# A change to a kernel

A Trainium2 kernel in Tile. Each change is traced through the code before it is run; then its result is given, and at the end why.

## The inputs

From the reference program:

~~~python
D_MODEL = 2048
BATCH = 1
SEQ = 256
DEPTH = 2
GRID_W = 64
CTX_LEN = 256
D_MIX = D_MODEL
D_CONV = D_MIX // 4
D_ATTN = D_MIX // 2
D_POOL = D_MIX // 4
N_HEADS = 8
V_DIM = D_ATTN // N_HEADS
QK_DIM = V_DIM // 2
ATTN_SCALE = QK_DIM ** -0.5
Q_BLOCK = 128
CONV_W = 3
POOL_WINDOWS = (2, 4, 8, 16)
N_POOL_GROUPS = 4
POOL_GROUP = D_POOL // N_POOL_GROUPS
ROPE_THETA = 10000.0
LN_EPS = 1e-5
RMS_EPS = 1e-5
DEEPNORM_ALPHA = (2 * DEPTH) ** 0.25
DEEPNORM_BETA = (8 * DEPTH) ** -0.25
SPLIT_SIZES = (D_CONV, D_CONV, D_CONV, D_CONV, D_ATTN, D_ATTN, D_ATTN, D_ATTN, D_POOL, D_POOL)
SPLIT_POINTS = tuple(int(s) for s in np.cumsum(SPLIT_SIZES)[:-1])
D_IN = sum(SPLIT_SIZES)
ATT_K_OFF = 4 * D_CONV + D_ATTN
ATT_V_END = 4 * D_CONV + 3 * D_ATTN
DEPTH_2 = 1
HEAD_DIM = 128
N_HEADS_MOBA = D_MODEL // (2 * HEAD_DIM)
N_HEADS_FOX = D_MODEL // (2 * HEAD_DIM)
MOBA_WIDTH = N_HEADS_MOBA * HEAD_DIM
FOX_WIDTH = N_HEADS_FOX * HEAD_DIM
MOBA_BLOCK = 256
MOBA_TOPK = 3
def setup_inputs(seed=0):
    out = dict(first_inputs(seed))
    for name, value in second_inputs(seed + 1).items():
        if name != "x":
            out[name + "_2"] = value
    return out
def setup_inputs(seed=0):
    import zlib
    import numpy as np
    out = dict(_drawn_inputs(seed))
    spreads = {}
    factors = {'ctx': 2.933,
     'b_mod': 5.718,
     'lam_q1': 8.0,
     'lam_k1': 8.0,
     'lam_q2': 8.0,
     'lam_k2': 8.0,
     'subln_g': 8.0,
     'pool_scale': 8.0,
     'norm_mix_g_2': 5.645,
     'norm_mlp_g_2': 3.241,
     'norm_final_g_2': 2.764}
    for name, (base, spread) in spreads.items():
        noise = np.random.default_rng([zlib.crc32(name.encode()), seed]).standard_normal(out[name].shape)
        drawn = base * np.exp(spread * noise) if base else spread * noise
        out[name] = __import__('jax').numpy.asarray(drawn.astype(out[name].dtype))
    for name, factor in factors.items():
        out[name] = (out[name] * factor).astype(out[name].dtype)
    return out
~~~

## The kernel

This version passes the check below. Parts that the changes do not touch are left out, as marked.

~~~python
import math
from collections import deque
from contextlib import ExitStack
import numpy as np
import concourse.bass as bass
import concourse.tile as tile
from concourse import mybir
from concourse.masks import make_identity
from concourse._compat import with_exitstack
F32 = mybir.dt.float32
F32R = mybir.dt.float32r
AF = mybir.ActivationFunctionType
ALU = mybir.AluOpType
AX = mybir.AxisListType
PSUM = bass.MemoryType.PSUM
P = 128
D = 2048
KT = D // P
T = 256
NH = 8
ALPHA = 4.0 ** 0.25
LN_EPS = 1e-5
RMS_EPS = 1e-5
RMS_EPS_2 = 1e-6
QK_SCALE = 64.0 ** -0.5
HD_SCALE = 128.0 ** -0.5
LAM_INIT = [0.8 - 0.6 * math.exp(-0.3 * l) for l in range(2)]
WINDOWS = (2, 4, 8, 16)
NEG = -1.0e30
SWAP16 = [(i + 16) % 32 for i in range(32)]
CHUNK = 2
JS = 1
N_SIDE = (3, 6, 2, 2)
LOOKAHEAD = 2
SM = {}
_o = 0
for _n, _w in (("c", 32), ("bm", 64), ("cw", 24), ("sg", 2), ("ps", 8), ("lng", 16), ("lnb", 16),
               ("nmg", 16), ("nlg", 16), ("bf", 1)):
    SM[_n] = (_o, _o + _w)
    _o += _w
SM_W = _o
CS = {}
_o = 0
for _n, _w in (("sel2", 2), ("rc", 256), ("rs", 256), ("al", 512), ("fm", 512), ("hs", 1024)):
    CS[_n] = (_o, _o + _w)
    _o += _w
CS_W = _o
CS_1 = CS["al"][0]
@with_exitstack
def tile_two_blocks(ctx: ExitStack, tc: tile.TileContext, a: dict, out: bass.AP):
    nc = tc.nc
    pool = lambda name, bufs, **kw: ctx.enter_context(tc.tile_pool(name=name, bufs=bufs, **kw))
    cst = pool("cst", 1)
    p_wr = pool("wr", 3)
    p_wh = pool("wh", 3)
    p_wl = pool("wl", 3)
    p_ah = pool("ah", 4)
    p_al = pool("al", 4)
    p32 = pool("p32", 20)
    p_pp = pool("pp", 4)
# ... lines 61 to 67 left out
    ps_ax = pool("psax", 3, space=PSUM)
    dram = pool("dram", 1, space=bass.MemoryType.DRAM)
    mm = nc.tensor.matmul
    V, S, G = nc.vector, nc.scalar, nc.gpsimd
    def t32():
        return p32.tile([P, 512], F32, tag="p32", name="p32")
    def tmp(w=512):
        return p_tmp.tile([P, 512], F32, tag="tmp", name="tmp")[:, :w]
    def acc():
        return ps_mm.tile([P, 512], F32, tag="mm", name="acc")
    def aux():
        return ps_ax.tile([P, 512], F32, tag="ax", name="aux")
    def qs_tile():
        return p_qs.tile([P, 544], F32, tag="qs", name="qs")
    def small(w):
        return p_sm.tile([P, 16], F32, tag="small", name="small", bufs=24)[:, :w]
    sm = cst.tile([P, SM_W], F32, name="sm")
    S.dma_start(sm, a["sm"])
    cs = cst.tile([P, CS_1], F32, name="cs")
    S.dma_start(cs, a["cs"][:, :CS_1])
    def smc(n, i=0, w=1):
        return sm[:, SM[n][0] + i:SM[n][0] + i + w]
    def csc(n):
        return cs[:, CS[n][0]:CS[n][1]]
    ident = cst.tile([P, P], F32, name="ident")
    make_identity(nc, ident)
    mhalf = cst.tile([P, 16], F32, name="mhalf")
    G.memset(mhalf, -0.5)
    def rsqrt(v):
        r = small(v.shape[-1])
        G.tensor_tensor(r, v, mhalf[:, :v.shape[-1]], op=ALU.pow)
        return r
    lvt = tmp()
    lv = lvt.rearrange("p (a b c d) -> p a b c d", a=2, b=2, c=2)
    S.dma_start(lvt, bass.AP(tensor=a["lam"].tensor, offset=a["lam"].offset, ap=[[0, P], [1, 512]]))
    lp = tmp(256).rearrange("p (c d) -> p c d", d=64)
    V.tensor_mul(lp.rearrange("p (a b) d -> p a b d", a=2), lv[:, :, :, 0], lv[:, :, :, 1])
    ls = small(4)
    V.reduce_sum(ls, lp, axis=AX.X)
    le = small(4)
    S.activation(le, ls, AF.Exp)
    lam = cst.tile([P, 2], F32, name="lam")
    for l in range(2):
        V.tensor_sub(lam[:, l:l + 1], le[:, 2 * l:2 * l + 1], le[:, 2 * l + 1:2 * l + 2])
        V.tensor_scalar(lam[:, l:l + 1], lam[:, l:l + 1], LAM_INIT[l], None, op0=ALU.add)
    sgs = cst.tile([P, 2], F32, name="sgs")
    for l in range(2):
        V.tensor_scalar(sgs[:, l:l + 1], smc("sg", l), 1.0 - LAM_INIT[l], None, op0=ALU.mult)
    cc2 = cst.tile([P, KT, 2], F32, name="cc2")
    S.activation(cc2, smc("c", 0, 32).rearrange("p (k s) -> p k s", s=2), AF.Silu)
    csil = p_pp.tile([P, 512], F32, tag="pp", name="csil").rearrange("p (k m) -> p k m", m=32)
    G.memset(csil, 0.0)
    V.tensor_copy(csil[:, :, 0:2], cc2)
    ones = cst.tile([P, 32], F32, name="ones")
    G.memset(ones, 1.0)
    stream = deque()
    ready = deque()
    deferred = []
    def w_ap(name):
        n, *i = name
        return a[n][i[0]] if i else a[n]
    def entries(name, col0, ncols, korder, fn=None, nk=CHUNK):
        w = w_ap(name)
        return [(w, k0, nk, col0, ncols, fn and fn(k0)) for k0 in korder]
    def plan(*args):
        stream.extend(entries(*args))
    def weave(main, side, n_main, n_side):
        side, due = deque(side), 0
        for e in main:
            stream.append(e)
            due += n_side
            while due >= n_main:
                due -= n_main
                if side:
                    stream.append(side.popleft())
        return list(side)
    def fetch():
        w, k0, nk, col0, ncols, fn = stream.popleft()
        src = w[k0 * P:(k0 + nk) * P, col0:col0 + ncols].rearrange("(k p) n -> p k n", p=P)
        if fn:
            tag = fn.tag
            raw = (p_wr if tag == "raw" else p_wm).tile([P, CHUNK * 512], F32, tag=tag, name="mod")
# ... lines 150 to 154 left out
        raw = cut(p_wr.tile([P, CHUNK * 512], F32, tag="raw", name="raw"))
        nc.sync.dma_start(raw, src)
        hi = cut(p_wh.tile([P, CHUNK * 512], F32R, tag="hi", name="hi"))
        lo = cut(p_wl.tile([P, CHUNK * 512], F32R, tag="lo", name="lo"))
# ... lines 159 to 161 left out
    def fill():
        while stream and (sum(not callable(r[1]) for r in ready) < LOOKAHEAD):
            fn = stream[0][5]
            if fn and sum(callable(r[1]) and r[1].tag == fn.tag for r in ready) >= 2:
                break
            fetch()
    def side():
        fill()
        while ready and callable(ready[0][1]):
            raw, fn = ready.popleft()
            fn(raw)
            fill()
        for d in list(deferred):
            d[0] -= 1
            if d[0] <= 0:
                deferred.remove(d)
                d[1]()
    def wget():
        side()
        r = ready.popleft()
        fill()
        return r
    bgq = deque()
    def bg(n=1):
        while n and bgq:
            try:
                next(bgq[0])
                n -= 1
            except StopIteration:
                bgq.popleft()
    pace = [1, 0]
    def bg_step():
        pace[1] += 1
        if pace[1] >= pace[0]:
            pace[1] = 0
            bg()
    def drain(gen=None):
        while bgq and (gen is None or gen in bgq):
            bg()
    def later(gen):
        bgq.append(gen)
        return gen
    K16 = list(range(0, KT, CHUNK))
    def mm3(ps, lh, ll, rh, rl, start, stop):
        mm(ps, lh, rh, start=start, stop=False)
        mm(ps, lh, rl, start=False, stop=False)
        mm(ps, ll, rh, start=False, stop=stop)
    def lin_b(act, tok, consume, ncols=512, korder=K16, mid=None):
        ntok = tok.stop - tok.start
        nb = [(b * P, min(P, ncols - b * P)) for b in range((ncols + P - 1) // P)]
        ps = [acc() for _ in nb]
        for k0 in korder:
            hi, lo = wget()
            last = k0 == korder[-1]
            for (c, w), p in zip(nb, ps):
                for kk in range(CHUNK):
                    ah, al = act[k0 + kk]
                    mm3(p[:w, :ntok], hi[:, kk, c:c + w], lo[:, kk, c:c + w], ah[:, tok], al[:, tok],
                        k0 == korder[0] and kk == 0, last and kk == CHUNK - 1)
                if last:
                    consume(c // P, p[:w, :ntok])
            side()
            bg_step()
            if mid:
                mid(k0)
    def lin_a(act, tiles, consume, korder=K16, mid=None):
        ps = [acc() for _ in tiles]
        for k0 in korder:
            hi, lo = wget()
            last = k0 == korder[-1]
            nk, n = hi.shape[1:]
            for i, t in enumerate(tiles):
                for kk in range(nk):
                    ah, al = act[k0 + kk]
                    mm3(ps[i][:, :n], ah[:, t * P:(t + 1) * P], al[:, t * P:(t + 1) * P], hi[:, kk], lo[:, kk],
                        k0 == korder[0] and kk == 0, last and kk == nk - 1)
                if last:
                    consume(i, ps[i][:, :n])
            side()
            bg_step()
            if mid:
                mid(k0)
    class Act:
        def __init__(self, n, w):
            self.w, self.per = w, 2048 // w
            self.t = [(p_ah.tile([P, 2048], F32R, tag="ah", name="ah"), p_al.tile([P, 2048], F32R, tag="al", name="al"))
                      for _ in range(n // self.per)]
        def __getitem__(self, kt):
            j = (kt % self.per) * self.w
            return tuple(t[:, j:j + self.w] for t in self.t[kt // self.per])
        def block(self, kt, n, sl):
            j = (kt % self.per) * self.w
            return tuple(t[:, j:j + n * self.w].rearrange("p (k t) -> p k t", t=self.w)[:, :, sl]
                         for t in self.t[kt // self.per])
    new_act = Act
    def split(dst, src):
        h, lo = dst
        S.copy(h, src)
        V.tensor_sub(lo, src, h)
    scol = [cst.tile([P, KT, 2, 2], F32, name=f"scol{l}") for l in range(2)]
    grow = [dram.tile([2, D], F32, name=f"grow{l}") for l in range(2)]
    def set_cols(l, which, kt, n, ps):
        bias = smc("bm", l * 32 + which * KT + kt, n)[:, :, None].to_broadcast([P, n, 2])
        V.scalar_tensor_tensor(scol[l][:, kt:kt + n, :, which], ps[:, 0:2 * n].rearrange("p (b s) -> p b s", s=2),
                               float(which), bias, op0=ALU.add, op1=ALU.add)
    def mod_first(which, kt, n):
        st = {}
        ncols = n * P
        nk = CHUNK * 512 // ncols
        order = list(range(0, KT, nk))
        def fn(k0):
            def step(raw):
                if k0 == 0:
                    st["ps"] = aux()
                ps = st["ps"]
                for kk in range(nk):
                    k = k0 + kk
                    j = k % 4
                    mm(ps[32 * j:32 * j + 32, :ncols], csil[:, k, :], raw[:, kk, :], start=k < 4, stop=k >= KT - 4)
                if k0 == order[-1]:
                    r = tmp()
                    S.copy(r[:, :ncols], ps[:, :ncols])
                    st["r"] = r
                    deferred.append([2, finish])
            step.tag = ("mod", "raw")[k0 // nk % 2]
            return step
        def finish():
            ps = aux()
            for b in range(n):
                mm(ps[:, 2 * b:2 * b + 2], st["r"][:, b * P:(b + 1) * P], csc("sel2"), start=True, stop=True)
            set_cols(0, which, kt, n, ps)
        return entries(("w_mod", 0), which * D + kt * P, ncols, order, fn, nk)
    def mod_side(l, nt, streams=(0, 1), wait=5):
        st = {}
        def fn(k0):
            def step(raw):
                if k0 == 0:
                    for s in streams:
                        st[s] = p_ma.tile([P, 512], F32, tag=f"ma{s}", name=f"ma{s}")
                for kk in range(CHUNK):
                    k = k0 + kk
                    for s in streams:
                        if k == 0:
                            V.tensor_scalar(st[s], raw[:, kk, :], cc2[:, k, s:s + 1], None, op0=ALU.mult)
                        else:
                            V.scalar_tensor_tensor(st[s], raw[:, kk, :], cc2[:, k, s:s + 1], st[s], op0=ALU.mult,
                                                   op1=ALU.add)
                if k0 == K16[-1]:
                    deferred.append([wait, cols if nt < 8 else gate])
            step.tag = "mod"
            return step
        def cols():
            ps = aux()
            for b in range(4):
                for s in streams:
                    mm(ps[:, 2 * b + s:2 * b + s + 1], st[s][:, b * P:(b + 1) * P], ones[:, 0:1], start=True, stop=True)
            set_cols(l, nt // 4, nt % 4 * 4, 4, ps)
        def gate():
            o = (nt - 8) * 512
            br = tmp()
            S.dma_start(br[:64], bass.AP(tensor=a["b_mod"].tensor, offset=a["b_mod"].offset + l * 3 * D + 2 * D + o,
                                         ap=[[0, 64], [1, 512]]))
            ps = aux()
            for s in streams:
                mm(ps[32 * s:32 * s + 32, :], ones, st[s], start=True, stop=True)
            for s in streams:
                V.tensor_add(br[32 * s:32 * s + 32], ps[32 * s:32 * s + 32, :], br[32 * s:32 * s + 32])
                S.dma_start(grow[l][s:s + 1, o:o + 512], br[32 * s:32 * s + 1])
        return entries(("w_mod", l), nt * 512, 512, K16, fn)
    O = dict(cu=0, cb=512, cc=1024, cg=1536, q=2048, k=3072, v=4096, ag=5120, pu=6144, pg=6656)
    L_FIRST = [("v", 0), ("k", 0), ("q", 0), ("ag", 0), ("cu", 0)]
    L_REST = [("cc", 0), ("v", 1), ("k", 1), ("q", 1), ("ag", 1), ("cb", 0), ("cg", 0), ("pu", 0), ("pg", 0)]
    NTS = [nt for j in range(4) for nt in (j, 4 + j)]
    GROUPS = [(0, 2), (2, 2), (4, 4), (8, 4), (12, 4)]
    def layer_entries(l, names):
        return [e for n, g in names for e in entries(("w_in", l), O[n] + 512 * g, 512, K16)]
    BLOCKS = [(0, 512), (512, 512), (1024, 512), (1536, 256), (1792, 256)]
    KB = {512: K16, 256: list(range(0, KT, 2 * CHUNK))}
    def block_entries(name):
        return [e for c0, n in BLOCKS for e in entries(name, c0, n, KB[n], nk=CHUNK * 512 // n)]
    side0 = [e for nt in range(8, 12) for e in mod_side(0, nt)]
    side1 = [e for nt in NTS for e in mod_side(1, nt)]
    side2 = [e for nt in range(8, 12) for e in mod_side(1, nt, (1,))]
    srcs = [("ctx", 0), ("ctx", 1), ("x", 0), ("x", 1)]
    hT = new_act(KT, 512)
    def xload(kt, n):
        pcs = []
        for name, i in srcs:
            t = qs_tile()[:, :512]
            nc.sync.dma_start(t[:, :n * P], a[name][i * P:(i + 1) * P, kt * P:(kt + n) * P])
            pcs.append(t)
        return pcs
    def modulate(kt, pcs, b):
        ps = aux()
        for i in range(4):
            nc.tensor.transpose(ps[:, i * P:(i + 1) * P], pcs[i][:, b * P:(b + 1) * P], ident)
        f = tmp()
        for s in range(2):
            V.tensor_scalar(f[:, s * T:(s + 1) * T], ps[:, s * T:(s + 1) * T],
                            scol[0][:, kt + b, s, 1:2], scol[0][:, kt + b, s, 0:1], op0=ALU.mult, op1=ALU.add)
        split(hT[kt + b], f)
    ALL, CTX, X = slice(0, 512), slice(0, 256), slice(256, 512)
    def layer(l, hT):
        both = l == 0
        NT = 512 if both else 256
        ns = 2 if both else 1
        qs = ALL if both else X
        Y = {}
        st = {}
        def y_tile(i):
            if both:
                Y[i] = t32()
            else:
                if i % 2 == 0:
                    st["y", i // 2] = t32()
                Y[i] = st["y", i // 2][:, (i % 2) * T:(i % 2 + 1) * T]
            return Y[i]
        def pair(name, i):
            if both:
                return t32()
            if i % 2 == 0:
                st[name, i // 2] = t32()
            return st[name, i // 2][:, (i % 2) * T:(i % 2 + 1) * T]
        def rope(t):
            s, m = tmp(T), tmp(T)
            V.stream_shuffle(s, t, SWAP16)
            V.tensor_mul(s, s, csc("rs"))
            G.tensor_mul(m, t, csc("rc"))
            V.tensor_add(t, m, s)
        vt, kt_, qt_ = {}, {}, {}
        def do_v(g):
            def c(i, ps):
                vt[i, g] = t32()
                S.copy(vt[i, g], ps)
            lin_a(hT, [0, 1, 2, 3], c)
        def do_k(g):
            def c(b, ps):
                t = kt_[4 * g + b] = t32()
                S.copy(t, ps)
                rope(t[:, X])
            lin_b(hT, ALL, c)
        def do_q(g):
            def c(b, ps):
                t = qt_[4 * g + b] = pair("q", 4 * g + b)
                S.copy(t, ps)
                rope(t[:, X] if both else t)
            lin_b(hT, qs, c)
        def do_ag(g):
            def c(b, ps):
                S.activation(y_tile(4 + 4 * g + b), ps, AF.Silu)
            lin_b(hT, qs, c)
        def sh(t):
            return t.rearrange("p (s t) -> p s t", s=ns)
        def do_cu(_):
            def c(b, ps):
                S.copy(y_tile(b), ps)
            lin_b(hT, qs, c)
        def do_cc(_):
            def c(b, ps):
                v = tmp(NT)
                V.tensor_mul(v, ps, Y[b])
                w = lambda i: smc("cw", l * 12 + b * 3 + i)
                S.activation(Y[b], v, AF.Copy, scale=w(1))
                y3, v3 = sh(Y[b]), sh(v)
                V.scalar_tensor_tensor(y3[:, :, 1:], v3[:, :, :T - 1], w(0), y3[:, :, 1:], op0=ALU.mult, op1=ALU.add)
                V.scalar_tensor_tensor(y3[:, :, :T - 1], v3[:, :, 1:], w(2), y3[:, :, :T - 1], op0=ALU.mult,
                                       op1=ALU.add)
            lin_b(hT, qs, c)
        def do_cb(_):
            def c(b, ps):
                V.tensor_mul(Y[b], ps, Y[b])
            lin_b(hT, qs, c)
        def do_cg(_):
            def c(b, ps):
                s = tmp(NT)
                S.activation(s, ps, AF.Silu)
                G.tensor_mul(Y[b], Y[b], s)
            lin_b(hT, qs, c)
        def do_pu(_):
            pw = p_at.tile([P, 512], F32, tag="aT", name="pw", bufs=5).rearrange("p (g d) -> p g d", g=4)
            S.dma_start(pw, a["pool_w"][l].rearrange("g c d -> c g d"))
            PADW = 272
            def c(b, ps):
                u = qs_tile().rearrange("p (s t) -> p s t", s=2)[:, :ns]
                G.memset(u[:, :, 0:8], 0.0)
                G.memset(u[:, :, 264:272], 0.0)
                S.copy(u[:, :, 8:264], sh(ps))
                w = WINDOWS[b]
                cur, d, valid = u, 1, 0
                while d < w:
                    nx = qs_tile().rearrange("p (s t) -> p s t", s=2)[:, :ns]
                    valid += d
                    V.tensor_add(nx[:, :, valid:], cur[:, :, valid:], cur[:, :, valid - d:PADW - d])
                    cur, d = nx, 2 * d
                o = 8 + w // 2 - 1
                ic = tmp(T)
                S.dma_start(ic, bass.AP(tensor=a["invc"].tensor, offset=a["invc"].offset + b * T,
                                        ap=[[0, P], [1, T]]))
                dd = tmp(NT)
                V.tensor_mul(sh(dd), cur[:, :, o:o + T], ic[:, None, :].to_broadcast([P, ns, T]))
                V.tensor_sub(sh(dd), sh(dd), u[:, :, 8:264])
                def finish(y=y_tile(12 + b)):
                    pp = aux()
                    mm(pp[:, :NT], pw[:, b, :], dd, start=True, stop=True)
                    S.activation(y, pp[:, :NT], AF.Copy, scale=smc("ps", l * 4 + b))
                deferred.append([3 + b, finish])
            lin_b(hT, qs, c)
        def do_pg(_):
            def c(b, ps):
                s = tmp(NT)
                S.activation(s, ps, AF.Silu)
                G.tensor_mul(Y[12 + b], Y[12 + b], s)
            lin_b(hT, qs, c)
        JOBS = [(0, 0, 256), (128, 1, 256), (256, 2, 512), (384, 3, 512)] if both else [(0, 0, 512), (128, 1, 512)]
        NJ = len(JOBS)
        def parts(h):
# ... lines 478 to 480 left out
            L, H = slice(0, 64), slice(64, P)
# ... lines 482 to 489 left out
        def scores(h, qk, job):
# ... lines 491 to 503 left out
            for i in range(2):
                t = p_pp.tile([P, 512], F32, tag="pp", name="pp")[:, :nk]
# ... lines 506 to 514 left out
        def transp(job, e):
            nk = job[2]
            p = aux()
            for kt in range(nk // P):
                nc.tensor.transpose(p[:, kt * P:(kt + 1) * P], e[:, kt * P:(kt + 1) * P], ident)
            t = p_at.tile([P, 512], F32, tag="aT", name="aT", bufs=5)
            S.copy(t[:, :nk], p[:, :nk])
            return t
# ... lines 523 to 539 left out
        def outputs(h, at):
            p = aux()
            for o in range(NJ):
                nc.tensor.transpose(p[:, o * P:(o + 1) * P], at[:, o * P:(o + 1) * P], ident)
            V.scalar_tensor_tensor(Y[4 + h], p[:, :NJ * P], sgs[:, l:l + 1], Y[4 + h], op0=ALU.mult, op1=ALU.mult)
# ... lines 545 to 568 left out
        def products_first():
# ... lines 570 to 575 left out
            for j, (kt, n) in enumerate(GROUPS):
# ... lines 577 to 580 left out
                for m, (name, g) in enumerate(L_FIRST):
                    def c(i, ps):
                        if j == 0:
                            t = parts[name, i] = t32()
                            S.copy(t, ps)
                            return
                        t = parts[name, i]
                        V.tensor_add(t, ps, t)
                        if nxt:
                            return
                        if name == "v":
                            vt[i, g] = t
                        elif name == "ag":
                            Y[4 + i] = t
                            S.activation(t, t, AF.Silu)
                        elif name == "cu":
                            Y[i] = t
                        else:
                            (kt_ if name == "k" else qt_)[i] = t
                            rope(t[:, X])
                    def mid(k0):
                        if nxt and (m, k0) == ((3, kt) if n == 2 else (4, kt)):
                            for b in range(nxt[1]):
                                modulate(nxt[0], pcs, b)
                    if name == "v":
                        lin_a(hT, [0, 1, 2, 3], c, korder=korder, mid=mid)
                    else:
                        lin_b(hT, ALL, c, korder=korder, mid=mid)
                    if name == "q" and not nxt:
                        later(attention(range(4)))
        if both:
            products_first()
        for name, g in (L_REST if both else L_FIRST + L_REST):
            if not both and name == "k":
                pace[0] = 2
            if (name, g) == ("q", 1):
# ... lines 617 to 623 left out
    def mix_out(l, Y, resid):
        both = l == 0
        y = new_act(16, 512 if both else 256)
        for k in range(KT):
            split(y[k], Y[k])
        tiles = [0, 1, 2, 3] if both else [0, 1]
        z = {}
        stats = [p_sm.tile([P, len(BLOCKS), 6], F32, tag="bn", name="bn", bufs=4) for _ in tiles]
        for m, (c0, n) in enumerate(BLOCKS):
            nt, o = divmod(c0, 512)
            if o == 0:
                gate = {st: row(grow[l], st * D + nt * 512) for st in ((0, 1) if both else (1,))}
                for i in tiles:
                    z[i, nt] = t32()
                    G.dma_start(z[i, nt], resid(i, nt))
            def c(i, ps):
                g = gate[i // 2 if both else 1][:, o:o + n]
                x = z[i, nt][:, o:o + n]
                t = tmp(n)
                V.tensor_mul(t, ps, g)
                V.scalar_tensor_tensor(x, x, ALPHA, t, op0=ALU.mult, op1=ALU.add)
                V.bn_stats(stats[i][:, m, :], x)
            lin_a(y, tiles, c, korder=KB[n])
        return z, stats
    def ln_coef(stats):
        n = len(stats)
        mv = small(2 * n).rearrange("p (i c) -> p i c", c=2)
        for i in range(n):
            V.bn_aggr(mv[:, i, :], stats[i].rearrange("p a b -> p (a b)"))
        v, nb = small(n), small(n)
        V.tensor_scalar(v, mv[:, :, 1], LN_EPS, None, op0=ALU.add)
        r = rsqrt(v)
        V.scalar_tensor_tensor(nb, mv[:, :, 0], -1.0, r, op0=ALU.mult, op1=ALU.mult)
        return [(mv[:, i, 0:1], r[:, i:i + 1], nb[:, i:i + 1]) for i in range(n)]
    def row(src, off, t=None):
        if t is None:
            t = p_pp.tile([P, 512], F32, tag="pp", name="row")
        G.dma_start(t, bass.AP(tensor=src.tensor, offset=src.offset + off, ap=[[0, P], [1, 512]]))
        return t
    def rows(src, off=0):
        return [row(src, off + nt * 512, t32()) for nt in range(4)]
    stream.extend(mod_first(1, *GROUPS[0]) + mod_first(0, *GROUPS[0]))
    for j, (kt, n) in enumerate(GROUPS):
        w = [e for name, g in L_FIRST for e in entries(("w_in", 0), O[name] + 512 * g, 512, range(kt, kt + n, CHUNK))]
        if j + 1 < len(GROUPS):
            kt, n = GROUPS[j + 1]
            m = mod_side(0, kt // 4, wait=2) if j >= JS else mod_first(0, kt, n)
            m += mod_first(1, kt, n)
            rest = weave(w, m, 1, N_SIDE[j])
            assert not rest
        else:
            side0 = weave(w, side0, 1, 1)
    rest = weave(layer_entries(0, L_REST) + block_entries(("w_out", 0)), side0 + side1, 1, 1)
    assert not rest
    rest = weave(layer_entries(1, L_FIRST + L_REST), side2, 3, 1)
    assert not rest
    stream.extend(block_entries(("w_out", 1)))
    Y = layer(0, hT)
    ins = [a["ctx"], a["ctx"], a["x"], a["x"]]
    z, stats = mix_out(0, Y, lambda i, nt: ins[i][(i % 2) * P:(i % 2 + 1) * P, nt * 512:(nt + 1) * 512])
    fs = cst.tile([P, KT, 2], F32, name="fs")
    fb = cst.tile([P, KT, 2], F32, name="fb")
    bc = lambda n: smc(n, 0, 16)[:, :, None].to_broadcast([P, KT, 2])
    V.tensor_mul(fs, scol[1][:, :, :, 1], bc("lng"))
    V.tensor_mul(fb, scol[1][:, :, :, 1], bc("lnb"))
    V.tensor_add(fb, fb, scol[1][:, :, :, 0])
    x1 = dram.tile([T, D], F32, name="x1")
    hT = new_act(KT, 512)
    coef = ln_coef(stats)
    def next_layer():
        for nt in range(4):
            for i, (m, r, nb) in enumerate(coef):
                if i % 2:
                    S.activation(z[i, nt], z[i, nt], AF.Identity, scale=r, bias=nb)
                else:
                    V.tensor_scalar(z[i, nt], z[i, nt], r, nb, op0=ALU.mult, op1=ALU.add)
            for b in range(4):
                kt = 4 * nt + b
                ps = aux()
                for i in range(4):
                    nc.tensor.transpose(ps[:, i * P:(i + 1) * P], z[i, nt][:, b * P:(b + 1) * P], ident)
                f = tmp()
                S.activation(f[:, CTX], ps[:, CTX], AF.Identity, scale=fs[:, kt, 0:1], bias=fb[:, kt, 0:1])
                V.tensor_scalar(f[:, X], ps[:, X], fs[:, kt, 1:2], fb[:, kt, 1:2], op0=ALU.mult, op1=ALU.add)
                split(hT[kt], f)
                if b % 2:
# ... lines 710 to 718 left out
    Y = layer(1, hT)
# ... lines 720 to 745 left out
    def square_sum(x, ss, i, m):
        S.activation(tmp(x.shape[-1]), x, AF.Square, accum_out=ss[:, 5 * i + m:5 * i + m + 1])
    def rms(ss):
        s1, v = small(2), small(2)
        V.reduce_sum(s1, ss.rearrange("p (i c) -> p i c", c=5), axis=AX.X)
        V.tensor_scalar(v, s1, 1.0 / D, RMS_EPS_2, op0=ALU.mult, op1=ALU.add)
        r = rsqrt(v)
        return [r[:, i:i + 1] for i in range(2)]
    def norm_T(act, xs, rs, gain):
        for nt in range(4):
            n = []
            for i in range(2):
                t = t32()
                if i:
                    S.activation(t, xs[i, nt], AF.Copy, scale=rs[i])
                else:
                    V.tensor_scalar(t, xs[i, nt], rs[i], None, op0=ALU.mult)
                n.append(t)
            for b in range(4):
                kt = nt * 4 + b
                ps = aux()
                for i in range(2):
                    nc.tensor.transpose(ps[:, i * P:(i + 1) * P], n[i][:, b * P:(b + 1) * P], ident)
                h, lo = act[kt]
                S.activation(h, ps[:, :T], AF.Copy, scale=smc(gain, kt))
                V.scalar_tensor_tensor(lo, ps[:, :T], smc(gain, kt), h, op0=ALU.mult, op1=ALU.subtract)
                if b % 2:
                    yield
    x2 = z
    ss = small(10)
    G.memset(ss, 0.0)
    coef = ln_coef(stats)
    hn = new_act(KT, 256)
    by_pool = [(1, 2), (1, 3)]
    for i, nt in by_pool:
        t = x2[i, nt]
        S.activation(t, t, AF.Identity, scale=coef[i][1], bias=coef[i][2])
        G.tensor_mul(t, t, lng1[nt])
        G.tensor_add(t, t, lnb1[nt])
    for i, nt in [(0, 0), (0, 1), (0, 2), (0, 3), (1, 0), (1, 1)]:
        t = x2[i, nt]
        V.scalar_tensor_tensor(t, t, coef[i][0], lng1[nt], op0=ALU.subtract, op1=ALU.mult)
        V.scalar_tensor_tensor(t, t, coef[i][1], lnb1[nt], op0=ALU.mult, op1=ALU.add)
        square_sum(t, ss, i, nt)
    for i, nt in by_pool:
# ... lines 791 to 793 left out
    TK = slice(0, 256)
    st = {}
    def pair(name, i):
        if i % 2 == 0:
            st[name, i // 2] = t32()
        return st[name, i // 2][:, (i % 2) * T:(i % 2 + 1) * T]
    qk = {}
    vv = {}
    def do_qk(n, g):
        def c(b, ps):
            t = qk[n, 4 * g + b] = pair(n, 4 * g + b)
            if n[0] == "q":
                S.activation(t, ps, AF.Copy, scale=HD_SCALE)
            else:
                S.copy(t, ps)
        lin_b(hn, TK, c)
    def do_vv(n, g):
        def c(i, ps):
            vv[n, i, g] = qs_tile()[:, :512] if n == "va" else t32()
            S.copy(vv[n, i, g], ps)
        lin_a(hn, [0, 1], c)
    fc = cst.tile([P, T], F32, name="fc")
    fcol = cst.tile([P, 2, NH], F32, name="fcol")
    def do_f():
        def c(b, ps):
            G.memset(fc, 0.0)
            f, e, fone = tmp(T), tmp(T), tmp(T)
            V.tensor_scalar(f[:NH], ps, sm[:NH, SM["bf"][0]:SM["bf"][1]], None, op0=ALU.add)
            S.activation(e[:NH], f[:NH], AF.Abs)
            S.activation(e[:NH], e[:NH], AF.Exp, scale=-1.0)
            S.activation(e[:NH], e[:NH], AF.Ln, bias=1.0)
            V.scalar_tensor_tensor(f[:NH], f[:NH], 0.0, e[:NH], op0=ALU.min, op1=ALU.subtract)
            G.memset(fone, 1.0)
            V.tensor_tensor_scan(fc[:NH], fone[:NH], f[:NH], 0.0, op0=ALU.mult, op1=ALU.add)
            p = aux()
            for i in range(2):
                nc.tensor.transpose(p[:, i * P:(i + 1) * P], fc[:, i * P:(i + 1) * P], ident)
                S.copy(fcol[:, i, :], p[:, i * P:i * P + NH])
        lin_b(hn, TK, c, ncols=8)
    btab = {}
    for n in ("al", "fm", "hs"):
        o, e = CS[n]
        btab[n] = []
        for c0 in range(o, e, 512):
            t = qs_tile()[:, :512]
            G.dma_start(t, a["cs"][:, c0:c0 + 512])
            btab[n].append(t)
    def scores2(kind, h, i):
        q, k = qk["q" + kind, h], qk["k" + kind, h]
        nk = (i + 1) * P
        p = aux()
        mm(p[:, :nk], q[:, i * P:(i + 1) * P], k[:, 0:nk], start=True, stop=True)
        e = p_pp.tile([P, 512], F32, tag="pp", name="pp")[:, :nk]
        if kind == "a":
            slope = 2.0 ** (-8.0 * (h + 1) / NH)
            V.scalar_tensor_tensor(e, btab["al"][0][:, i * T:i * T + nk], slope, p[:, :nk], op0=ALU.mult, op1=ALU.add)
        else:
            cp = aux()
            mm(cp[:, :nk], btab["hs"][h // 4][:, (h % 4) * P:(h % 4 + 1) * P], fc[:, 0:nk], start=True, stop=True)
            V.scalar_tensor_tensor(e, btab["fm"][0][:, i * T:i * T + nk], fcol[:, i, h:h + 1], p[:, :nk],
                                   op0=ALU.add, op1=ALU.add)
            V.tensor_add(e, e, cp[:, :nk])
        mx, s, r = small(1), small(1), small(1)
        V.reduce_max(mx, e, axis=AX.X)
        V.tensor_scalar(mx, mx, -1.0, None, op0=ALU.mult)
        S.activation(e, e, AF.Exp, bias=mx, accum_out=s)
        V.reciprocal(r, s)
        V.tensor_scalar(e, e, r, None, op0=ALU.mult)
        return e
    def transp2(e0, e1):
        p = aux()
        nc.tensor.transpose(p[:, 0:P], e0, ident)
        for kt in range(2):
            nc.tensor.transpose(p[:, P + kt * P:P + (kt + 1) * P], e1[:, kt * P:(kt + 1) * P], ident)
        t = p_at.tile([P, 512], F32, tag="aT", name="aT", bufs=5)
        S.copy(t[:, :3 * P], p[:, :3 * P])
        return t
    def values2(kind, h, t, dst):
        g, hc = divmod(h, 4)
        vs = [vv["v" + kind, i, g][:, hc * P:(hc + 1) * P] for i in range(2)]
        p = aux()
        mm(p[:, 0:T], vs[0], t[:, 0:T], start=True, stop=False)
        mm(p[:, P:T], vs[1], t[:, T:T + P], start=False, stop=True)
        split(dst[h], p[:, :T])
    def attention2(kind, dst):
        es, aT = {}, {}
        for n in range(NH + 2):
            if n < NH:
                es[n] = [scores2(kind, n, i) for i in range(2)]
            yield
            if 0 <= n - 2:
                values2(kind, n - 2, aT.pop(n - 2), dst)
            if 0 <= n - 1 < NH:
                aT[n - 1] = transp2(*es.pop(n - 1))
            yield
    aA = aB = None
    for n, g in ORDER2:
        if n == "f":
# ... lines 892 to 905 left out
        def c(b, ps):
            sga[4 * j + b] = t = pair("sga", 4 * j + b)
            S.activation(t, ps, AF.Sigmoid)
        lin_b(hn, TK, c)
    for j in range(4):
        def c(b, ps):
            V.tensor_mul(sga[4 * j + b], ps, sga[4 * j + b])
# ... lines 913 to 915 left out
    for j in range(4):
        sgb = {}
        def c(b, ps):
            sgb[b] = pair("sgb", b)
            S.activation(sgb[b], ps, AF.Sigmoid)
        lin_b(hn, TK, c)
        def c(b, ps):
            t = sgb[b]
            V.tensor_mul(t, ps, t)
            G.tensor_add(t, t, sga[4 * j + b])
            split(mg[4 * j + b], t)
        lin_b(aB, TK, c, korder=K8)
    ss = small(10)
    for m, (c0, n) in enumerate(BLOCKS):
        def c(i, ps):
            t = x2[i, c0 // 512][:, c0 % 512:c0 % 512 + n]
            V.tensor_add(t, ps, t)
            square_sum(t, ss, i, m)
        lin_a(mg, [0, 1], c, korder=KB[n])
    hm = new_act(KT, 256)
    later(norm_T(hm, x2, rms(ss), "nlg"))
    bg(2)
    nfg = rows(a["norm_final_g_2"])
    ss = small(10)
    for q in range(4):
        u = new_act(16, 256)
        for j in range(4):
            def c(b, ps):
                t = tmp(T)
                S.activation(t, ps, AF.Relu)
                G.tensor_mul(t, t, t)
                split(u[4 * j + b], t)
            lin_b(hm, TK, c)
        for m, (c0, n) in enumerate(BLOCKS if q == 3 else [(512 * j, 512) for j in range(4)]):
            def c(i, ps):
                nt, o = divmod(c0, 512)
                t = x2[i, nt][:, o:o + n]
                V.tensor_add(t, ps, t)
                if q == 3:
                    square_sum(t, ss, i, m)
                    (V if nt == 3 else G).tensor_mul(t, t, nfg[nt][:, o:o + n])
            lin_a(u, [0, 1], c, korder=KB[n])
    for i, r in enumerate(rms(ss)):
        for nt in range(4):
            t = x2[i, nt]
            if nt % 2:
                S.activation(t, t, AF.Copy, scale=r)
            else:
                V.tensor_scalar(t, t, r, None, op0=ALU.mult)
            nc.sync.dma_start(out[i * P:(i + 1) * P, nt * 512:(nt + 1) * 512], t)
def _constants():
    cs = np.zeros((P, CS_W), np.float32)
    def put(n, v):
        cs[:, CS[n][0]:CS[n][1]] = v.reshape(P, -1)
    p = np.arange(P)
    put("sel2", (p[:, None] % 32 == np.arange(2)[None, :]).astype(np.float32))
    n = 16
    inv = (np.float32(10000.0) ** (-np.arange(n, dtype=np.float32) / np.float32(n))).astype(np.float32)
    pos = np.arange(T)
    row, col = (pos // 64).astype(np.float32), (pos % 64).astype(np.float32)
    j = p % 16
    ang = np.where(((p % 64) // 32 == 0)[:, None], row[None, :], col[None, :]).astype(np.float32) * inv[j][:, None]
    put("rc", np.cos(ang.astype(np.float64)).astype(np.float32))
    sgn = np.where((p % 32) // 16 == 0, -1.0, 1.0)[:, None]
    put("rs", (sgn * np.sin(ang.astype(np.float64))).astype(np.float32))
    q = np.arange(T)
    dist = (q[:, None] - q[None, :]).astype(np.float32)
    al = np.where(dist >= 0, -np.abs(dist), NEG).astype(np.float32)
    fm = np.where(dist >= 0, 0.0, NEG).astype(np.float32)
    put("al", al.reshape(2, P, T).transpose(1, 0, 2))
    put("fm", fm.reshape(2, P, T).transpose(1, 0, 2))
    hs = np.zeros((P, NH, P), np.float32)
    for h in range(NH):
        hs[h, h, :] = -1.0
    put("hs", hs)
    invc = np.zeros((4, T), np.float32)
    for i, w in enumerate(WINDOWS):
        lo, hi = np.clip(q - w // 2, 0, T), np.clip(q + w - w // 2, 0, T)
        invc[i] = 1.0 / (hi - lo).astype(np.float32)
    return cs, invc
_BIG = ["ctx", "w_mod", "b_mod", "w_in", "pool_w", "w_out", "ln_g", "ln_b", "w_in_2", "w_proj_a_2", "w_proj_b_2",
        "w_out_2", "w_up_2", "w_down_2", "norm_final_g_2"]
def _layout(i):
    arr = {n: np.ascontiguousarray(i[n]) for n in _BIG}
    arr["x"] = np.ascontiguousarray(i["x"][0])
    arr["ctx"] = np.ascontiguousarray(i["ctx"][0])
    sm = np.zeros((P, SM_W), np.float32)
    def put(n, v):
        sm[:, SM[n][0]:SM[n][1]] = v.reshape(P, -1)
    cols = lambda v: np.asarray(v).reshape(-1, P).T
    put("c", np.stack([cols(i["c_ctx"]), cols(i["c"][0])], axis=2))
    put("bm", np.concatenate([cols(i["b_mod"][l][:2 * D]) for l in range(2)], axis=1))
    put("cw", np.stack([np.asarray(i["conv_w"][l]).reshape(3, 4, P).transpose(2, 1, 0) for l in range(2)], axis=1))
    put("sg", np.asarray(i["subln_g"]).T)
    put("ps", np.stack([cols(i["pool_scale"][l]) for l in range(2)], axis=1))
    put("lng", cols(i["ln_g"][0]))
    put("lnb", cols(i["ln_b"][0]))
    put("nmg", cols(i["norm_mix_g_2"]))
    put("nlg", cols(i["norm_mlp_g_2"]))
    sm[:NH, SM["bf"][0]] = i["b_forget_2"]
    arr["sm"] = sm
    arr["lam"] = np.ascontiguousarray(np.stack([np.stack([i["lam_q1"][l], i["lam_k1"][l], i["lam_q2"][l],
                                                          i["lam_k2"][l]]) for l in range(2)]))
    arr["cs"], arr["invc"] = _constants()
    return arr
def kernel(**inputs):
# ... lines 1022 to 1026 left out
    for name, v in arr.items():
        arrays[f"in_{name}_dram"] = v
        args[name] = nc.dram_tensor(f"in_{name}_dram", v.shape, mybir.dt.from_np(v.dtype), kind="ExternalInput").ap()
    out = nc.dram_tensor("out_0_dram", (T, D), F32, kind="ExternalOutput").ap()
# ... lines 1031 to 1035 left out
~~~

## The check

Each version is built for the chip and then run in the instruction-level simulator with its race detector on. The run must end, and the outputs must be finite and agree with the reference within bounds. A version can fail by a data race, a semaphore race, a deadlock, NaN or inf, wrong values, a read of memory that it has not written, or a refusal by the build. The simulator fills memory that was never written with NaN and refuses most reads of bytes that still belong to an earlier tile. Tile gives a tile its slot at its first write; tiles of one tag take their slots in the order in which the code first writes them, while other ready work may be reordered; a deadlock over slots is found when the kernel is built.

## Change 1, to the kernel above

~~~diff
--- before.py
+++ after.py
@@ -30,7 +30,7 @@
 SWAP16 = [(i + 16) % 32 for i in range(32)]
 CHUNK = 2
 JS = 1
-N_SIDE = (3, 6, 2, 2)
+N_SIDE = (12, 24, 8, 8)
 LOOKAHEAD = 2
 SM = {}
 _o = 0
@@ -41,7 +41,7 @@
 SM_W = _o
 CS = {}
 _o = 0
-for _n, _w in (("sel2", 2), ("rc", 256), ("rs", 256), ("al", 512), ("fm", 512), ("hs", 1024)):
+for _n, _w in (("rc", 256), ("rs", 256), ("al", 512), ("fm", 512)):
     CS[_n] = (_o, _o + _w)
     _o += _w
 CS_W = _o
@@ -260,10 +260,9 @@
         V.tensor_sub(lo, src, h)
     scol = [cst.tile([P, KT, 2, 2], F32, name=f"scol{l}") for l in range(2)]
     grow = [dram.tile([2, D], F32, name=f"grow{l}") for l in range(2)]
-    def set_cols(l, which, kt, n, ps):
+    def set_cols(l, which, kt, n, sums):
         bias = smc("bm", l * 32 + which * KT + kt, n)[:, :, None].to_broadcast([P, n, 2])
-        V.scalar_tensor_tensor(scol[l][:, kt:kt + n, :, which], ps[:, 0:2 * n].rearrange("p (b s) -> p b s", s=2),
-                               float(which), bias, op0=ALU.add, op1=ALU.add)
+        V.scalar_tensor_tensor(scol[l][:, kt:kt + n, :, which], sums, float(which), bias, op0=ALU.add, op1=ALU.add)
     def mod_first(which, kt, n):
         st = {}
         ncols = n * P
@@ -288,8 +287,10 @@
         def finish():
             ps = aux()
             for b in range(n):
-                mm(ps[:, 2 * b:2 * b + 2], st["r"][:, b * P:(b + 1) * P], csc("sel2"), start=True, stop=True)
-            set_cols(0, which, kt, n, ps)
+                nc.tensor.transpose(ps[:, b * P:(b + 1) * P], st["r"][:, b * P:(b + 1) * P], ident)
+            sums = small(2 * n).rearrange("p (b s) -> p b s", s=2)
+            V.reduce_sum(sums, ps[:, :n * P].rearrange("p (b j s) -> p b s j", b=n, j=4)[:, :, :2, :], axis=AX.X)
+            set_cols(0, which, kt, n, sums)
         return entries(("w_mod", 0), which * D + kt * P, ncols, order, fn, nk)
     def mod_side(l, nt, streams=(0, 1), wait=5):
         st = {}
@@ -312,10 +313,16 @@
             return step
         def cols():
             ps = aux()
-            for b in range(4):
-                for s in streams:
-                    mm(ps[:, 2 * b + s:2 * b + s + 1], st[s][:, b * P:(b + 1) * P], ones[:, 0:1], start=True, stop=True)
-            set_cols(l, nt // 4, nt % 4 * 4, 4, ps)
+            for s in streams:
+                mm(ps[32 * s:32 * s + 32, :], ones, st[s], start=True, stop=True)
+            r = st[0][:64]
+            S.copy(r, ps[:64])
+            def finish():
+                pt = aux()[:, :256].rearrange("p (b r) -> p b r", b=4)
+                for b in range(4):
+                    nc.tensor.transpose(pt[:, b, :], r[:, b * P:(b + 1) * P], ident[:64, :64])
+                set_cols(l, nt // 4, nt % 4 * 4, 4, pt.rearrange("p b (s t) -> p b s t", s=2)[:, :, :, 0])
+            deferred.append([2, finish])
         def gate():
             o = (nt - 8) * 512
             br = tmp()
@@ -666,10 +673,11 @@
     for j, (kt, n) in enumerate(GROUPS):
         w = [e for name, g in L_FIRST for e in entries(("w_in", 0), O[name] + 512 * g, 512, range(kt, kt + n, CHUNK))]
         if j + 1 < len(GROUPS):
-            kt, n = GROUPS[j + 1]
-            m = mod_side(0, kt // 4, wait=2) if j >= JS else mod_first(0, kt, n)
-            m += mod_first(1, kt, n)
-            rest = weave(w, m, 1, N_SIDE[j])
+            if j >= JS:
+                m = [e for p in zip(mod_side(0, GROUPS[j + 1][0] // 4, wait=2), mod_first(1, *GROUPS[j + 1])) for e in p]
+            else:
+                m = mod_first(0, *GROUPS[j + 1]) + mod_first(1, *GROUPS[j + 1])
+            rest = weave(w, m, 4, N_SIDE[j])
             assert not rest
         else:
             side0 = weave(w, side0, 1, 1)
@@ -814,6 +822,7 @@
         lin_a(hn, [0, 1], c)
     fc = cst.tile([P, T], F32, name="fc")
     fcol = cst.tile([P, 2, NH], F32, name="fcol")
+    frow = []
     def do_f():
         def c(b, ps):
             G.memset(fc, 0.0)
@@ -825,19 +834,24 @@
             V.scalar_tensor_tensor(f[:NH], f[:NH], 0.0, e[:NH], op0=ALU.min, op1=ALU.subtract)
             G.memset(fone, 1.0)
             V.tensor_tensor_scan(fc[:NH], fone[:NH], f[:NH], 0.0, op0=ALU.mult, op1=ALU.add)
+            fd = dram.tile([NH, T], F32, name="fd")
+            G.dma_start(fd, fc[:NH])
+            for j in range(NH // 2):
+                t = qs_tile()[:, :512]
+                G.dma_start(t, bass.AP(tensor=fd.tensor, offset=fd.offset + j * 512, ap=[[0, P], [1, 512]]))
+                frow.append(t)
+            deferred.append([7, columns])
+        def columns():
             p = aux()
             for i in range(2):
                 nc.tensor.transpose(p[:, i * P:(i + 1) * P], fc[:, i * P:(i + 1) * P], ident)
                 S.copy(fcol[:, i, :], p[:, i * P:i * P + NH])
         lin_b(hn, TK, c, ncols=8)
     btab = {}
-    for n in ("al", "fm", "hs"):
+    for n in ("al", "fm"):
         o, e = CS[n]
-        btab[n] = []
-        for c0 in range(o, e, 512):
-            t = qs_tile()[:, :512]
-            G.dma_start(t, a["cs"][:, c0:c0 + 512])
-            btab[n].append(t)
+        btab[n] = qs_tile()[:, :512]
+        G.dma_start(btab[n], a["cs"][:, o:e])
     def scores2(kind, h, i):
         q, k = qk["q" + kind, h], qk["k" + kind, h]
         nk = (i + 1) * P
@@ -846,13 +860,11 @@
         e = p_pp.tile([P, 512], F32, tag="pp", name="pp")[:, :nk]
         if kind == "a":
             slope = 2.0 ** (-8.0 * (h + 1) / NH)
-            V.scalar_tensor_tensor(e, btab["al"][0][:, i * T:i * T + nk], slope, p[:, :nk], op0=ALU.mult, op1=ALU.add)
+            V.scalar_tensor_tensor(e, btab["al"][:, i * T:i * T + nk], slope, p[:, :nk], op0=ALU.mult, op1=ALU.add)
         else:
-            cp = aux()
-            mm(cp[:, :nk], btab["hs"][h // 4][:, (h % 4) * P:(h % 4 + 1) * P], fc[:, 0:nk], start=True, stop=True)
-            V.scalar_tensor_tensor(e, btab["fm"][0][:, i * T:i * T + nk], fcol[:, i, h:h + 1], p[:, :nk],
+            V.scalar_tensor_tensor(e, btab["fm"][:, i * T:i * T + nk], fcol[:, i, h:h + 1], p[:, :nk],
                                    op0=ALU.add, op1=ALU.add)
-            V.tensor_add(e, e, cp[:, :nk])
+            V.tensor_sub(e, e, frow[h // 2][:, h % 2 * T:h % 2 * T + nk])
         mx, s, r = small(1), small(1), small(1)
         V.reduce_max(mx, e, axis=AX.X)
         V.tensor_scalar(mx, mx, -1.0, None, op0=ALU.mult)
@@ -968,7 +980,6 @@
     def put(n, v):
         cs[:, CS[n][0]:CS[n][1]] = v.reshape(P, -1)
     p = np.arange(P)
-    put("sel2", (p[:, None] % 32 == np.arange(2)[None, :]).astype(np.float32))
     n = 16
     inv = (np.float32(10000.0) ** (-np.arange(n, dtype=np.float32) / np.float32(n))).astype(np.float32)
     pos = np.arange(T)
@@ -984,10 +995,6 @@
     fm = np.where(dist >= 0, 0.0, NEG).astype(np.float32)
     put("al", al.reshape(2, P, T).transpose(1, 0, 2))
     put("fm", fm.reshape(2, P, T).transpose(1, 0, 2))
-    hs = np.zeros((P, NH, P), np.float32)
-    for h in range(NH):
-        hs[h, h, :] = -1.0
-    put("hs", hs)
     invc = np.zeros((4, T), np.float32)
     for i, w in enumerate(WINDOWS):
         lo, hi = np.clip(q - w // 2, 0, T), np.clip(q + w - w // 2, 0, T)
~~~

### Trace

1. Hunks in order.
- `N_SIDE` becomes (12, 24, 8, 8), used with `weave(w, m, 4, ...)`.
- `CS` loses "sel2" and "hs"; `CS_1` becomes 512.
- `set_cols` takes a `sums` view in place of a PSUM tile.
- `mod_first.finish` transposes into one aux bank, then reduces into a `small`.
- `mod_side.cols` does row sums into an aux bank, copies them over `st[0][:64]`, and defers a new `finish` by 2.
- The side list for j >= 1 is a zip of `mod_side` and `mod_first(1, ...)`.
- `do_f` stores `fc` to DRAM `fd`, loads four `qs` tiles as `frow`, and defers `columns` by 7.
- `btab` holds two `qs` tiles; `scores2` loses `cp` and subtracts `frow`.
- `_constants` drops the two removed puts.

2. Does the weave rate change, and do the asserts hold? With n_main=4 and n_side=12, `due += 12` gives three pops per main, as 1 and 3 did. 24/4 is six and 8/4 is two. For j=0, `GROUPS[1]` is (2,2): nk = 1024/256 = 4, so 4+4 = 8 side entries over 5 mains at three each, which fits. For j=1, both zipped lists have 8 entries (nk = 2), 16 in all, over 5 mains at six each. For j=2 and 3 there are 16 over 10 mains at two each. `assert not rest` holds, and zip drops nothing because the lengths are equal.

3. Constants. "rc" is 0..256, "rs" 256..512, "al" 512..1024, "fm" 1024..1536. `cs` is loaded from `[:, :512]`, which covers rc and rs, the only names `csc` still uses. No reader of "sel2" or "hs" remains in the printed code.

4. `mod_first.finish`. `mm` wrote `ps[32*j:32*j+32]` for j 0..3, so all 128 partitions of `r` are written. After a transpose the column index within a block is 32*j + s. The rearrangement "p (b j s) -> p b s j", cut to s < 2 and summed over j, gives [128, n, 2]. That equals what the `sel2` product summed. `small(2 * n)` is at most 8 wide, within 16. VectorE reads one PSUM input and writes SBUF, which is legal.

5. `cols`. `ones` is [128, 32], so each stream's product fills 32 partitions and all 512 columns of the bank. Both streams are present whenever `cols` is chosen, because only the gate lists pass `(1,)`. So `ps[:64]` is fully written before `S.copy(r, ps[:64])`. The copy overwrites `st[0]` after the matmul read it, an ordering that Tile derives from the accesses. The 64-row transpose with `ident[:64, :64]` gives [128, 64] per block; columns 0 and 32 are the two streams, as `[:, :, :, 0]` picks. The values are sound.

6. When does that `finish` run, compared with the first read of `scol`? The reader is `modulate`, through `scol[0][:, kt + b, s, 0:1]`, called by `mid` when `(m, k0) == ((3, kt) if n == 2 else (4, kt))`. `mid` comes after `side()` in the same loop trip. `side()` is called twice per main entry: inside `wget`, and after the matmuls. Each call runs all leading callables and then decrements every element of `list(deferred)`.

7. Group j=1, (2,2), prepares (4,4). The stream is M0, six sides, M1, six sides, M2, four sides, M3, M4. In the zip the last `mod_side` step has index 14 and the last `mod_first` step index 15. Both stand after M2.
- Call A, after M2's matmuls: both steps run. They append `[2, cols]` and `[2, finish]`, and the same call lowers both to 1.
- Call B, in the `wget` of M3: both reach 0. `mod_first`'s finish writes column 1 of `scol[0]` for kt 4..7. `cols` runs and appends `[2, finish]`; the iteration is over a copied list, so this new element is not lowered.
- Call C, after M3's matmuls: 2 becomes 1.
- `mid` then runs with m=3 and k0=2. `n == 2`, so `modulate(4, pcs, b)` runs for b = 0..3.
- Call D, in the `wget` of M4: 1 becomes 0, and only here does `set_cols(0, 0, 4, 4, ...)` write `scol[0][:, 4:8, :, 0]`.

8. Could some other write fill those bytes earlier? `set_cols` is the only printed writer of `scol`. For layer 0, which=0, kt 4..7, the only caller is `mod_side(0, 1)`, because `mod_first(0, ...)` is used only for (0,2) and (2,2). No memset covers `scol`. Lines 577 to 580 are left out; the names `korder`, `nxt` and `pcs` are used after them, and the condition on `n` and `kt` is printed.

9. Was the order met before the change? There the eight `mod_side` entries came first, ending at index 7, after M1. `cols` ran in the `wget` of M2 and called `set_cols` at once, a full main before `mid`. The change moves the last step later by one main and adds two more `side()` calls. That gives a concrete reversal.

10. Could Tile reorder the write ahead of the read? It derives dependencies from the order in which the code issues accesses. A write issued after a read of the same bytes is a write-after-read, so it is held behind. The tile `scol[0]` already has its slot from the group 0 and group 1 writes, so no allocation complaint precedes it. `scol` is in the `cst` pool, and `scol[0][:, 4:8, :, 0]` holds nothing written.

11. Group j=2 for comparison: ten mains, two sides each, so index 14 and 15 follow main 7. `cols` runs in the `wget` of main 8 (m=4, k0=4), and its `finish` is due in the next `wget`. `mid` fires at m=4, k0=kt, which is main 8. The same miss occurs.

12. Remaining places, briefly. `fd` is [8, 256]; offset j*512 holds heads 2j and 2j+1, matching `frow[h // 2][:, h % 2 * T:...]`, and the sign agrees with the old -1 selector. Whether `columns` at delay 7 precedes the first fox score depends on `ORDER2` and lines that are left out. The capacity of the `qs` pool is left out too.

13. Weighing. The one certain fault is in step 7: program order fixes it on every schedule. `modulate` for kt 4 takes as its additive scalar a column of `scol[0]` that nobody has written. The simulator holds NaN there, and hT would carry it onward, but the first event is the read itself. The forecast is a failure as a read of never-written memory, with NaN as the nearest alternative name for it.

Verdict before the run: it reads memory that it has not written, or goes out of bounds (chance of passing: 4 in 100).

### Result

The version read memory that it had not written, or went out of bounds.

~~~text
RuntimeError: Attempt to read data for sbuf tensor scol0_139 (id: 19) accessed memory that's uninitialized
~~~

## Trying a fix

Steps 7 and 11 found this fault. The message's `scol0_139` is the SBUF tile `scol[0]`; its id 19 is no address. The repair must put the nested `finish` of `cols` into the `side()` call just before `mid`, so its delay of 2 is the line to change; this serves groups 1 to 3 alike.

~~~diff
--- before.py
+++ after.py
@@ -323,5 +323,5 @@
                     nc.tensor.transpose(pt[:, b, :], r[:, b * P:(b + 1) * P], ident[:64, :64])
                 set_cols(l, nt // 4, nt % 4 * 4, 4, pt.rearrange("p b (s t) -> p b s t", s=2)[:, :, :, 0])
-            deferred.append([2, finish])
+            deferred.append([1, finish])
         def gate():
             o = (nt - 8) * 512
~~~

In group 1 `cols` runs in the `wget` of M3, and a delay of 1 expires in the `side()` after M3's matmuls, before `mid`; in groups 2 and 3 the same holds at main 8. No tile is added, only the order of aux uses shifts slightly. The first fault may hide another: `columns`, deferred by 7, could come after the first read of `fcol`, depending on the left-out `ORDER2`. A pass is likely. Chance of passing: 86 in 100.

The patched version passed the check.

The pass confirms that a delay of 1 puts the write of the shift columns before `mid`; the patched version was not run on a chip. It cures the fault and keeps the zip and the transposes. It gives up one `side()` call between `S.copy(r, ps[:64])` and the transposes, also in layer 1, where no reader is that near. The delay was not the only line that could change, for the write need only be issued at some point before `mid`: by the same count, which was not run, listing the `mod_side` entries ahead of those of `mod_first` again would also do it with the delay of 2.

## Why change 1 failed

A dependency follows the order in which the code issues accesses, so a read issued first is never held for a later write. Before the change two things protected `modulate`: the `mod_side` entries stood ahead of those of `mod_first`, and `cols` called `set_cols` at once. The zip and the second deferral together used up that margin. A chip would be harmed: it would add whatever those SBUF bytes held.

The trace in hindsight. Steps 6 to 8 decided it, and step 9 compared it correctly with the earlier order. The same miss in step 11 was real by the count, and the one changed delay mends it too. Step 7 took `nxt` and `korder` from left-out lines, as step 8 noted. Step 12 left open the `columns` delay of 7 and the `qs` capacity; the patched version keeps those lines, so the build and the simulator accept them there.

To carry over. When a deferred callback gains a second deferral, or its side list is interleaved, count the `side()` calls from its last entry to the first reader for each group, and check that the write is issued first.
